# A change to a kernel

A Trainium2 kernel in Tile. Each change is traced through the code before it is run; then its result is given, and at the end why.

## The inputs

From the reference program:

~~~python
D_MODEL = 1024
BATCH = 1
SEQ = 1024
DEPTH = 1
N_DIFF_HEADS = 4
DIFF_HEAD_DIM = 64
DIFF_WIDTH = N_DIFF_HEADS * 2 * DIFF_HEAD_DIM
N_MLA_HEADS = 4
MLA_NOPE_DIM = 128
MLA_ROPE_DIM = 64
MLA_QK_DIM = MLA_NOPE_DIM + MLA_ROPE_DIM
MLA_V_DIM = 128
MLA_Q_RANK = 384
MLA_KV_RANK = 256
MLA_WIDTH = N_MLA_HEADS * MLA_V_DIM
MIX_WIDTH = DIFF_WIDTH + MLA_WIDTH
IN_WIDTH = 3 * DIFF_WIDTH + MLA_Q_RANK + MLA_KV_RANK + MLA_ROPE_DIM
IN_SPLITS = [DIFF_WIDTH, 2 * DIFF_WIDTH, 3 * DIFF_WIDTH,
             3 * DIFF_WIDTH + MLA_Q_RANK, 3 * DIFF_WIDTH + MLA_Q_RANK + MLA_KV_RANK]
D_FF = -(-8 * D_MODEL // (3 * 256)) * 256
N_MOD = 6
Q_BLOCK = 128
ROPE_THETA = 10000.0
EPS = 1e-6
kernel_name = "hybrid_diffattn_mla_adaln_block"
_drawn_inputs = setup_inputs
def setup_inputs(seed: int = 0) -> dict:
    key = jax.random.key(seed)
    ks = jax.random.split(key, 24)
    f32 = jnp.float32
    def w(k, fan_in, fan_out, mult=1.0):
        return jax.random.normal(k, (DEPTH, fan_in, fan_out), f32) * (fan_in ** -0.5) * mult
    def gain(k, n):
        return 1.0 + 0.1 * jax.random.normal(k, (DEPTH, n), f32)
    gate_offset = jnp.repeat(jnp.array([0.0, 0.0, 1.0, 0.0, 0.0, 1.0], f32), D_MODEL)
    return {
        "x": jax.random.normal(ks[0], (BATCH, SEQ, D_MODEL), f32),
        "c": jax.random.normal(ks[1], (BATCH, D_MODEL), f32),
        "w_ada": w(ks[2], D_MODEL, N_MOD * D_MODEL, 0.1),
        "b_ada": 0.02 * jax.random.normal(ks[3], (DEPTH, N_MOD * D_MODEL), f32) + gate_offset[None],
        "g_mix": gain(ks[4], D_MODEL),
        "w_in": w(ks[5], D_MODEL, IN_WIDTH),
        "lambda_q1": 0.1 * jax.random.normal(ks[6], (DEPTH, DIFF_HEAD_DIM), f32),
        "lambda_k1": 0.1 * jax.random.normal(ks[7], (DEPTH, DIFF_HEAD_DIM), f32),
        "lambda_q2": 0.1 * jax.random.normal(ks[8], (DEPTH, DIFF_HEAD_DIM), f32),
        "lambda_k2": 0.1 * jax.random.normal(ks[9], (DEPTH, DIFF_HEAD_DIM), f32),
        "g_diff_out": gain(ks[10], 2 * DIFF_HEAD_DIM),
        "g_q_lat": gain(ks[11], MLA_Q_RANK),
        "w_q_up": w(ks[12], MLA_Q_RANK, N_MLA_HEADS * MLA_QK_DIM),
        "g_kv_lat": gain(ks[13], MLA_KV_RANK),
        "w_kv_up": w(ks[14], MLA_KV_RANK, N_MLA_HEADS * (MLA_NOPE_DIM + MLA_V_DIM)),
        "w_out": w(ks[15], MIX_WIDTH, D_MODEL),
        "g_ffn": gain(ks[16], D_MODEL),
        "w_ffn_gate": w(ks[17], D_MODEL, D_FF),
        "w_ffn_up": w(ks[18], D_MODEL, D_FF),
        "w_ffn_down": w(ks[19], D_FF, D_MODEL),
        "g_final": 1.0 + 0.1 * jax.random.normal(ks[20], (D_MODEL,), f32),
    }
def setup_inputs(seed=0):
    import zlib
    import numpy as np
    out = dict(_drawn_inputs(seed))
    spreads = {}
    factors = {'lambda_q1': 200.0,
     'lambda_k2': 200.0,
     'g_q_lat': 6.939,
     'g_kv_lat': 4.117,
     'lambda_k1': 8.0}
    for name, (base, spread) in spreads.items():
        noise = np.random.default_rng([zlib.crc32(name.encode()), seed]).standard_normal(out[name].shape)
        drawn = base * np.exp(spread * noise) if base else spread * noise
        out[name] = __import__('jax').numpy.asarray(drawn.astype(out[name].dtype))
    for name, factor in factors.items():
        out[name] = (out[name] * factor).astype(out[name].dtype)
    return out
~~~

## The kernel

This version passes the check below. Parts that the changes do not touch are left out, as marked.

~~~python
from contextlib import ExitStack
import numpy as np
import concourse.bass as bass
import concourse.tile as tile
from concourse import mybir
F32 = mybir.dt.float32
F32R = mybir.dt.float32r
AF = mybir.ActivationFunctionType
ALU = mybir.AluOpType
P = 128
S = 1024
D = 1024
KT = 8
NF = 22
EPS = 1e-6
SLOPES = [0.25, 0.0625, 0.015625, 0.00390625]
MLA_SCALE = 192 ** -0.5
NBUF = 49
LT = 4
PD = 1
DSP = 2
ALLOW = [(6, 'rope'), (15, ('qup', 2)), (25, ('kvup', 1)), (34, None)]
SPILL = 'gpsimd'
DS = 4
ND = 2
LA = 5
PUMP = (2, 2)
LC = 1
KEEP = [(n, (0, b)) for n in ("qn", "kn", "qp") for b in range(2)]
LEAD = 2
COMB = lambda h, i: i < 5 or i%2
ND0 = 3
WOE = [('vector', 'gpsimd', None), ('vector', 'gpsimd', None), ('vector', 'gpsimd', None), ('vector', 'gpsimd', None), ('gpsimd', 'vector', None), ('gpsimd', 'vector', None), ('gpsimd', 'vector', None), ('gpsimd', 'vector', None)]
WOL = {-9: 0, -8: 1, -7: 2, -3: 3, 2: 5, 4: 7}
WOD = {1: [0], 3: [1], 5: [2]}
AL = {6: 0, 7: 2}
FILL0 = (1, 1, 1, 1)
LEAD2 = 4
GSP = 'gpsimd'
AHEAD = 4
DN = 4
LV = 2
NFILL = 20
GQ = 18
GK = 3
LA0 = 2
QRE = 'gpsimd'
ORD0 = [(1, 1), (0, 1), (0, 2), (1, 2), (0, 2), (0, 0), (0, 0), (0, 0), (1, 0), (1, 0), (1, 0), (1, 0)]
IT0 = (0, 4, 1, 2, 3, 5, 6, 7)
NLATE = 1
class Stream:
    def __init__(self, ahead):
        self.items = []
        self.index = {}
        self.d = 0
        self.p = 0
        self.ahead = ahead
        self.end = 0
    def allow(self, name=None):
        self.end = len(self.items) if name is None else self.index[name] + 1
    def add(self, name, dma, prep):
        self.index[name] = len(self.items)
        self.items.append((dma, prep))
    def load(self, n=1):
        for _ in range(n):
            if self.d < len(self.items):
                self.items[self.d][0]()
                self.d += 1
    def pump(self, n=1):
        for _ in range(n):
            if self.p >= self.end:
                return
            while self.d <= self.p:
                self.load()
            self.items[self.p][1]()
            self.p += 1
            while self.d < min(self.p + self.ahead, self.end):
                self.load()
    def need(self, name):
        self.end = max(self.end, self.index[name] + 1)
        while self.p <= self.index[name]:
            self.pump()
def emit(ctx, tc, a, out, dbg=None, rec=None):
    nc = rec or tc.nc
    con = ctx.enter_context(tc.tile_pool(name="con", bufs=1))
    sp = ctx.enter_context(tc.tile_pool(name="sp", bufs=1))
    sm = ctx.enter_context(tc.tile_pool(name="sm", bufs=1))
    pp = ctx.enter_context(tc.tile_pool(name="pp", bufs=1, space=bass.MemoryType.PSUM))
    dr = ctx.enter_context(tc.tile_pool(name="dr", bufs=1, space=bass.MemoryType.DRAM))
    cnt = [0]
    def nm(s):
        cnt[0] += 1
        return f"{s}_{cnt[0]}"
    def slot(shape, dt, name):
        n = nm(name)
        if rec:
            rec.alloc(n)
        return sp.tile([P] + list(shape), dt, name=n, tag="s", bufs=NBUF)
    def psd():
        return pp.tile([P, 2, 512], F32, name=nm("psd"), tag="d", bufs=ND)
    def psb():
        return pp.tile([P, 512], F32, name=nm("psb"), tag="b", bufs=8 - 2 * ND)
    def small(w, name, bufs=6):
        return sm.tile([P, w], F32, name=nm(name), tag=name, bufs=bufs)
    def f(ap):
        return ap.bitcast(F32)
    ld = nc.sync.dma_start
    mm = nc.tensor.matmul
    pin = tc.keep_in_program_order
    sd = getattr(nc, SPILL).dma_start
    deferred = []
    def defer(n, fn):
        deferred.append([n, fn])
    def tick():
        for e in deferred:
            e[0] -= 1
        ready = [e for e in deferred if e[0] <= 0]
        deferred[:] = [e for e in deferred if e[0] > 0]
        for e in ready:
            e[1]()
    def flush():
        while deferred:
            tick()
    def sub(eng, o, x, y):
        eng.tensor_tensor(out=o, in0=x, in1=y, op=ALU.subtract)
    def split(raw, hi, lo, eng=None, heng=None):
        if heng is None:
            nc.scalar.copy(hi, raw)
        else:
            heng.tensor_copy(hi, raw)
        sub(eng or nc.vector, lo, raw, f(hi))
    vecs = slot([1024], F32, "vecs")
    ld(out=vecs[:78, 0:128], in_=a["vecs"])
    ident = con.tile([P, P], F32, name="ident")
    ld(out=ident, in_=a["ident"])
    ones = con.tile([P, P], F32, name="ones")
    nc.vector.memset(ones, 1.0)
    mhalf = con.tile([P, 8], F32, name="mhalf")
    nc.vector.memset(mhalf, -0.5)
    warm = con.tile([P, 1], F32, name="warm")
    nc.scalar.activation(warm, ones[:, 0:1], AF.Silu)
    V = con.tile([P, 78], F32, name="V")
    V1 = con.tile([P, 48], F32, name="V1")
    cact = con.tile([P, 8], F32, name="cact")
    acol = con.tile([P, 2, 8], F32, name="acol")
    fcol = con.tile([P, 2, 8], F32, name="fcol")
    g08 = con.tile([P, 1], F32, name="g08")
    rsd = con.tile([P, 4, 8], F32, name="rsd")
    rs1 = con.tile([P, 4, 8], F32, name="rs1")
    neglam = con.tile([P, 1], F32, name="neglam")
    xr = {}
    def load_x(t):
        xr[t] = slot([1024], F32, "x")
        ld(out=xr[t], in_=a["x"][t * P:(t + 1) * P, :])
    tmp = psb()
    nc.tensor.transpose(tmp[:, 0:78], vecs[:78, 0:128], ident[:78, :78])
    nc.vector.tensor_copy(V, tmp[:, 0:78])
    nc.vector.tensor_scalar(out=V1, in0=V[:, 8:56], scalar1=1.0, scalar2=None, op0=ALU.add)
    nc.vector.tensor_scalar(out=g08, in0=V[:, 77:78], scalar1=0.8, scalar2=None, op0=ALU.mult)
    nc.scalar.activation(cact, V[:, 0:8], AF.Silu)
    def bcol(sec, j):
        return V[:, 8 + 8 * sec + j:9 + 8 * sec + j]
    def b1col(sec, j):
        return V1[:, 8 * sec + j:8 * sec + j + 1]
    def rstd_of(ss, n, w=1, out_=None):
        r = out_ if out_ is not None else small(w, "rstd")
        nc.gpsimd.tensor_scalar(out=r, in0=ss, scalar1=1.0 / n, scalar2=EPS, op0=ALU.mult, op1=ALU.add)
        nc.gpsimd.tensor_tensor(out=r, in0=r, in1=mhalf[:, 0:w], op=ALU.pow)
        return r
    adar = {}
    W = {}
    def load_ada(k):
        adar[k] = [slot([4, 256], F32, "ada") for _ in range(2)]
        for q in range(2):
            ld(out=adar[k][q], in_=a["ada_a"][k, :, q * 4:(q + 1) * 4, :])
    def ada_cols(k):
        acc = slot([2, 256], F32, "acc")
        for kt in range(8):
            src = adar[k][kt // 4][:, kt % 4, :]
            c = cact[:, kt:kt + 1]
            if kt < 2:
                nc.vector.tensor_scalar(out=acc[:, kt, :], in0=src, scalar1=c, scalar2=None, op0=ALU.mult)
            else:
                nc.vector.scalar_tensor_tensor(out=acc[:, kt % 2, :], in0=src, scalar=c, in1=acc[:, kt % 2, :],
                                               op0=ALU.mult, op1=ALU.add)
        nc.vector.tensor_tensor(out=acc[:, 0, :], in0=acc[:, 0, :], in1=acc[:, 1, :], op=ALU.add)
        ps = psb()
        for s in range(2):
            mm(ps[:, s:s + 1], lhsT=acc[:, 0, s * 128:(s + 1) * 128], rhs=ones[:, 0:1], start=True, stop=True)
        nc.vector.scalar_tensor_tensor(out=acol[:, 0, k:k + 1], in0=ps[:, 0:1], scalar=b1col(1, k),
                                       in1=V[:, 56 + k:57 + k], op0=ALU.add, op1=ALU.mult)
        nc.vector.tensor_tensor(out=acol[:, 1, k:k + 1], in0=ps[:, 1:2], in1=bcol(0, k), op=ALU.add)
        del adar[k]
    raws = {}
    def witem(st, name, src, shape, eng=None, split_=None, view=None):
        def dma():
            raws[name] = slot(shape, F32, "raw")
            ld(out=raws[name], in_=src)
        def prep():
            hi = slot(shape, F32R, "whi")
            lo = slot(shape, F32R, "wlo")
            split(raws[name], hi, lo, eng)
            W[name] = (hi, lo)
            del raws[name]
        st.add(name, dma, prep)
    load_ada(0)
    for t in range(4):
        load_x(t)
    st = Stream(3)
    win = a["w_in"]
    for k in range(8):
        st.add(("ada", k), (lambda k=k: load_ada(k)) if k else (lambda: None), lambda k=k: ada_cols(k))
        witem(st, ("s0", k), win[k * P:(k + 1) * P, 0:1024], [1024], nc.gpsimd)
    for t in range(4, 8):
        st.add(("x", t), lambda t=t: load_x(t), lambda t=t: x_norm(t))
    accs = {}
    def ada_items(sec, done):
        for kt in range(8):
            def dma(kt=kt):
                raws[("ad", sec, kt)] = slot([1024], F32, "adr")
                ld(out=raws[("ad", sec, kt)], in_=a["w_ada"][kt * P:(kt + 1) * P, sec * 1024:(sec + 1) * 1024])
            def prep(kt=kt):
                src = raws.pop(("ad", sec, kt))
                c = cact[:, kt:kt + 1]
                if kt == 0:
                    accs[sec] = slot([1024], F32, "acc")
                    nc.vector.tensor_scalar(out=accs[sec], in0=src, scalar1=c, scalar2=None, op0=ALU.mult)
                else:
                    nc.vector.scalar_tensor_tensor(out=accs[sec], in0=src, scalar=c, in1=accs[sec],
                                                   op0=ALU.mult, op1=ALU.add)
                if kt == 7:
                    acc = accs.pop(sec)
                    defer(3, lambda: done(acc))
            st.add(("ad", sec, kt), dma, prep)
    gbc = {}
    def row_bc(sec):
        def dma():
            raws[("gb", sec)] = slot([1024], F32, "gbr")
            ld(out=raws[("gb", sec)], in_=a["b_ada"][0:1, sec * 1024:(sec + 1) * 1024].to_broadcast([P, 1024]))
        st.add(("gb", sec), dma, lambda: None)
        def done(acc):
            g = slot([1024], F32, "gbc")
            br = raws.pop(("gb", sec))
            for n in range(2):
                ps = psb()
                pin(mm(ps, lhsT=ones, rhs=acc[:, n * 512:(n + 1) * 512], start=True, stop=True))
                nc.vector.tensor_tensor(out=g[:, n * 512:(n + 1) * 512], in0=ps, in1=br[:, n * 512:(n + 1) * 512], op=ALU.add)
            gbc[sec] = g
        ada_items(sec, done)
    def col_sec(sec, fin):
        def done(acc):
            ps = psb()
            for j in range(8):
                pin(mm(ps[:, j:j + 1], lhsT=acc[:, j * 128:(j + 1) * 128], rhs=ones[:, 0:1], start=True, stop=True))
            fin(ps)
        ada_items(sec, done)
    def fin_scf(ps):
        nc.vector.tensor_tensor(out=fcol[:, 0, :], in0=ps[:, 0:8], in1=V1[:, 32:40], op=ALU.add)
        nc.vector.tensor_tensor(out=fcol[:, 0, :], in0=fcol[:, 0, :], in1=V[:, 64:72], op=ALU.mult)
    def fin_shf(ps):
        nc.vector.tensor_tensor(out=fcol[:, 1, :], in0=ps[:, 0:8], in1=V[:, 32:40], op=ALU.add)
    row_bc(2)
    col_sec(4, fin_scf)
    for q in range(4):
        witem(st, ("dv", q), win[q * 256:(q + 1) * 256, 1024:1536].rearrange("(k p) n -> p k n", p=P), [2, 512], nc.gpsimd)
    for q in range(4):
        witem(st, ("lq", q), win[q * 256:(q + 1) * 256, 1536:1920].rearrange("(k p) n -> p k n", p=P), [2, 384])
    col_sec(3, fin_shf)
    row_bc(5)
    def load_tabs():
        raws["rope"] = slot([8, 2, 64], F32, "rope")
        ld(out=raws["rope"], in_=a["rope"])
    for q in range(3):
        n = 3 if q < 2 else 2
        witem(st, ("lk", q), win[q * 384:q * 384 + n * 128, 1920:2240].rearrange("(k p) n -> p k n", p=P), [n, 320])
    st.add("rope", load_tabs, lambda: None)
    for k in range(3):
        witem(st, ("qup", k), a["w_q_up"][k * P:(k + 1) * P, :], [768], nc.gpsimd)
    for k in range(2):
        witem(st, ("kvup", k), a["w_kv_up"][k * P:(k + 1) * P, :], [1024], nc.gpsimd)
    def x_norm(t):
        junk = slot([1024], F32, "junk")
        ss = small(1, "ss")
        nc.scalar.activation(junk, xr[t], AF.Square, accum_out=ss)
        r = rstd_of(ss, D)
        nc.vector.tensor_scalar(out=xr[t], in0=xr[t], scalar1=r, scalar2=None, op0=ALU.mult)
    hT = {}
    def make_h(hf, k):
        ps = psb()
        for t in range(4):
            nc.tensor.transpose(ps[:, t * 128:(t + 1) * 128], xr[hf * 4 + t][:, k * 128:(k + 1) * 128], ident)
        if k % 2 == 0:
            hT[hf, k // 2] = (slot([2, 512], F32R, "hh"), slot([2, 512], F32R, "hl"))
        hi, lo = (z[:, k % 2, :] for z in hT[hf, k // 2])
        tmp = slot([512], F32, "ht")
        nc.scalar.activation(tmp, ps, AF.Identity, scale=acol[:, 0, k:k + 1], bias=acol[:, 1, k:k + 1])
        split(tmp, hi, lo)
    def h_op(hf, k):
        hi, lo = hT[hf, k // 2]
        return hi[:, k % 2, :], lo[:, k % 2, :]
    def mm3(o, A, B, start, stop):
        (ah, al), (bh, bl) = A, B
        mm(o, lhsT=ah, rhs=bh, start=start, stop=False)
        mm(o, lhsT=ah, rhs=bl, start=False, stop=False)
        mm(o, lhsT=al, rhs=bh, start=False, stop=stop)
    scr = {}
    def scratch(name, shape):
        scr[name] = dr.tile(shape, F32, name="scr_" + name)
    scratch("q", [4, 2, P, 2, 512])
    scratch("k", [4, 2, P, 2, 512])
    scratch("dv", [4, 2, P, 2, 4, 128])
    scratch("mv", [4, 2, P, 2, 4, 128])
    scratch("qn", [4, 2, P, 2, 512])
    scratch("kn", [4, 2, P, 2, 512])
    scratch("qp", [2, 2, P, 2, 512])
    def evac(ps, scale, hi, lo):
        if scale == 1.0:
            nc.scalar.copy(hi, ps)
            sub(nc.vector, lo, ps, f(hi))
        else:
            nc.scalar.activation(hi, ps, AF.Copy, scale=scale)
            nc.vector.scalar_tensor_tensor(out=lo, in0=ps, scalar=scale, in1=f(hi), op0=ALU.mult, op1=ALU.subtract)
    def evac_qk(ps, m, hf):
        E = slot([2, 512], F32R, "E")
        h = m % 4
        evac(ps, -0.125 / SLOPES[h] if m < 4 else 1.0, E[:, 0, :], E[:, 1, :])
        def spill():
            q = scr["q" if m < 4 else "k"][h, hf].rearrange("(l r) m t -> l m r t", l=2)
            for l in range(2):
                sd(out=q[l], in_=f(E[:, l, :]))
        defer(DS, spill)
    st.need(("ada", 0))
    for t in range(4):
        x_norm(t)
    st.load(6)
    def g1(hf):
        d = [psd() for _ in range(2)]
        tgt = [d[m // 2][:, m % 2, :] for m in range(4)] + [psb(), psb()]
        def prep(k):
            if hf == 0:
                st.need(("s0", k))
            make_h(hf, k)
        prep(0)
        prep(1)
        for k in range(8):
            w = W["s0", k]
            for m in range(6):
                mm3(tgt[m], [z[:, m * 128:(m + 1) * 128] for z in w], h_op(hf, k), k == 0, k == 7)
            if k + 2 < 8:
                prep(k + 2)
            if hf or k >= 6:
                st.pump(2)
        last = []
        for m in range(6, 8):
            d2 = psb()
            last.append(d2)
            for k in range(8):
                mm3(d2, [z[:, m * 128:(m + 1) * 128] for z in W["s0", k]], h_op(hf, k), k == 0, k == 7)
            for e in range(3):
                evac_qk(tgt[(m - 6) * 3 + e], (m - 6) * 3 + e, hf)
                tick()
                st.pump(1)
        for m in range(6, 8):
            evac_qk(last[m - 6], m, hf)
            tick()
    st.ahead = 5
    st.allow(("ad", 2, 3))
    g1(0)
    st.need(("x", 7))
    st.ahead = 4
    st.allow(("dv", 3))
    g1(1)
    st.need(("dv", 3))
    st.allow(("ad", 5, 7))
    vt = {}
    def evac_v(ps, name, t):
        if t % 2 == 0:
            vt[name] = (slot([2, 512], F32R, "vh"), slot([2, 512], F32R, "vl"))
        hi, lo = vt[name]
        evac(ps, 1.0, hi[:, t % 2, :], lo[:, t % 2, :])
        if t % 2 == 0:
            return
        def spill():
            for l, z in ((0, hi), (1, lo)):
                for tt in range(2):
                    u = t - 1 + tt
                    sd(out=scr[name][:, u // 4, :, l, u % 4, :].rearrange("h p d -> p h d"),
                       in_=f(z[:, tt, :]).rearrange("p (h d) -> p h d", h=4))
        defer(DS, spill)
    ql = {}
    kvl = {}
    KB = {}
    lat = {}
    def lat_q(t):
        d = psb()
        for k in range(8):
            A = [z[:, (t % 4) * 128:(t % 4 + 1) * 128] for z in h_op(t // 4, k)]
            mm3(d[:, 0:384], A, [z[:, k % 2, :] for z in W["lq", k // 2]], k == 0, k == 7)
        n = slot([384], F32, "latq")
        ss = small(1, "ssq")
        nc.scalar.activation(n, d[:, 0:384], AF.Square, accum_out=ss)
        nc.scalar.activation(n, d[:, 0:384], AF.Copy, scale=rstd_of(ss, 384))
        lat["q", t] = n
    def lat_k(t):
        d = psb()
        for k in range(8):
            A = [z[:, (t % 4) * 128:(t % 4 + 1) * 128] for z in h_op(t // 4, k)]
            mm3(d[:, 0:320], A, [z[:, k % 3, :] for z in W["lk", k // 3]], k == 0, k == 7)
        n = slot([640], F32, "latk")
        ss = small(1, "ssk")
        nc.scalar.activation(n[:, 0:256], d[:, 0:256], AF.Square, accum_out=ss)
        rk = rstd_of(ss, 256)
        cs = raws["rope"][:, t, 0, :]
        sn = raws["rope"][:, t, 1, :]
        x = n[:, 512:576]
        nc.scalar.copy(x, d[:, 256:320])
        e = nc.gpsimd
        e.tensor_tensor(out=n[:, 384:448], in0=x, in1=cs, op=ALU.mult)
        e.tensor_tensor(out=n[:, 448:480], in0=x[:, 32:64], in1=sn[:, 0:32], op=ALU.mult)
        e.tensor_tensor(out=n[:, 480:512], in0=x[:, 0:32], in1=sn[:, 32:64], op=ALU.mult)
        for u in range(2):
            e.tensor_tensor(out=n[:, 256 + 64 * u:320 + 64 * u], in0=n[:, 384:448], in1=n[:, 448:512], op=ALU.add)
        nc.vector.tensor_scalar(out=n[:, 0:256], in0=d[:, 0:256], scalar1=rk, scalar2=None, op0=ALU.mult)
        lat["k", t] = n
    def lat_T(kind, hf):
        dst, n, col = (ql, 3, 72) if kind == "q" else (kvl, 2, 75)
        pair = None
        for c in range(3):
            ps = psb()
            for t in range(4):
                nc.tensor.transpose(ps[:, t * 128:(t + 1) * 128], lat[kind, hf * 4 + t][:, c * 128:(c + 1) * 128], ident)
# ... lines 432 to 447 left out
    def evac_E(ps, scale, name, idx):
        E = slot([2, 512], F32R, "E")
        evac(ps, scale, E[:, 0, :], E[:, 1, :])
        if (name, idx) in KEEP:
            op[(name,) + idx] = E
        else:
            defer(DS, lambda: sd(out=scr[name][idx], in_=f(E)))
    def up_feat(hf, h, name):
        d = psb()
        if name == "qn":
            n, c0, src, key = 3, h * 192, ql, "qup"
        else:
            n, c0, src, key = 2, h * 256, kvl, "kvup"
        for k in range(n):
            mm3(d, [z[:, c0:c0 + 128] for z in W[key, k]], src[hf, k], k == 0, k == n - 1)
        evac_E(d, -1.0 if name == "qn" else 1.0, name, (h, hf))
        tick()
    qr = {}
    def up_qpe(hf):
        for tt in range(4):
# ... lines 468 to 470 left out
            for k in range(3):
                A = [z[:, tt * 128:(tt + 1) * 128] for z in ql[hf, k]]
                B = [z.rearrange("p (h c) -> p h c", c=192)[:, :, 128:192] for z in W["qup", k]]
# ... lines 474 to 489 left out
    def up_qpe_T(hf):
        for hp in range(2):
            E = slot([2, 512], F32R, "qp")
# ... lines 493 to 505 left out
    def up_v(hf, tt):
        d = psb()
        for k in range(2):
            A = [z[:, tt * 128:(tt + 1) * 128] for z in kvl[hf, k]]
            B = [z.rearrange("p (h c) -> p h c", c=256)[:, :, 128:256] for z in W["kvup", k]]
            mm3(d, A, B, k == 0, k == 1)
        evac_v(d, "mv", hf * 4 + tt)
        tick()
    tabs = con.tile([P, 2, 1024], F32, name="tabs")
    pin(ld(out=tabs, in_=a["tabs"]))
    lam = slot([256], F32, "lam")
    ld(out=lam, in_=a["lam"].to_broadcast([P, 256]))
# ... lines 518 to 525 left out
    st2 = Stream(2)
    def row_item(key, src, sec, eng=nc.gpsimd, leng=None, heng=None):
        def dma():
            raws[key] = slot([1024], F32, "raw")
            ld(out=raws[key], in_=src)
        def prep():
            r = raws.pop(key)
            hi = slot([1024], F32R, "dhi")
            lo = slot([1024], F32R, "dlo")
            eng.tensor_tensor(out=r, in0=r, in1=gbc[sec], op=ALU.mult)
            split(r, hi, lo, leng, heng)
            W[key] = (hi, lo)
        st2.add(key, dma, prep)
    def down_item(fi):
        row_item(("down", fi), a["w_down"][fi * P:(fi + 1) * P, :], 5)
    def g_item(fi):
        witem(st2, ("g", fi), scr["g"][fi], [1024])
    for k in range(8):
        row_item(("wo", k), a["w_out"][k * P:(k + 1) * P, :], 2, *(e and getattr(nc, e) for e in WOE[k]))
    def ops_items(kind, c):
        key = (kind, c)
        def raw(u):
            def dma():
                raws[key, u] = slot([8, 128], F32, "raw")
                ld(out=raws[key, u], in_=a["w_" + kind][2 * c + u])
            return dma
        def pair(name, src):
            n = src.shape[1]
            hi = slot([n, 128], F32R, "whi")
            lo = slot([n, 128], F32R, "wlo")
            split(src, hi, lo)
            for z in range(n // 4):
                W[name[z], c, kind] = (hi[:, 4 * z:4 * z + 4, :], lo[:, 4 * z:4 * z + 4, :])
        def first():
            pair("12", raws[key, 0])
        def sums():
            r1, r2 = raws[key, 0], raws[key, 1]
            s = slot([8, 128], F32, "ssum")
            t = slot([8, 128], F32, "ssum")
            add = nc.gpsimd.tensor_tensor
            add(out=s[:, 0:4, :], in0=r2[:, 0:4, :], in1=r2[:, 4:8, :], op=ALU.add)
            sub(nc.gpsimd, s[:, 4:8, :], s[:, 0:4, :], r1[:, 0:4, :])
            pair("56", s)
            sub(nc.gpsimd, t[:, 0:4, :], r1[:, 0:4, :], r2[:, 0:4, :])
            sub(nc.gpsimd, t[:, 4:8, :], r1[:, 4:8, :], s[:, 4:8, :])
            raws[key, 2] = t
        def third():
            pair("73", raws.pop((key, 2)))
        def fourth():
            raws.pop((key, 0))
            r = raws.pop((key, 1))
            w = slot([8, 128], F32R, "w4")
            split(r[:, 4:8, :], w[:, 0:4, :], w[:, 4:8, :])
            W["4", c, kind] = (w[:, 0:4, :], w[:, 4:8, :])
        none = lambda: None
        return [(("A",) + key, raw(0), first), (("S",) + key, raw(1), sums), (("T",) + key, none, third),
                (("D",) + key, none, fourth)]
    NP = NF // 2
    KINDS = ("gate", "up")
    scratch("g", [NF, P, 1024])
    for c in range(NP):
        its = [it for kind in KINDS for it in ops_items(kind, c)]
        for z in IT0 if c == 0 else range(8):
            st2.add(*its[z])
    for fi in range(NF):
        down_item(fi)
        g_item(fi)
    def load_t(key, src):
        t = slot([2, 512], F32R, "op")
        if key[0] in "AQ":
            r = src[0:64] if key[0] == "A" else src[64:128]
            for u in range(2):
                ld(out=f(t[u * 64:(u + 1) * 64]), in_=r)
        else:
            ld(out=f(t), in_=src)
        op[key] = t
    def loads_of(kind, h, hf):
        r = []
        if kind == "D":
            r.append(lambda: load_t(("A", h, hf), scr["q"][h, hf]))
            for b in range(hf + 1):
                r.append(lambda b=b: load_t(("K", h, b), scr["k"][h, b]))
            r.insert(1, lambda: load_t(("Q", h, hf), scr["q"][h, hf]))
            for b in range(hf + 1):
                r.append(lambda b=b: load_t(("DV", h, b), scr["dv"][h, b].rearrange("p l t d -> p l (t d)")))
        else:
            if h % 2 == 0 and ("qp", (h // 2, hf)) not in KEEP:
                r.append(lambda: load_t(("qp", h // 2, hf), scr["qp"][h // 2, hf]))
            for n in ("qn", "kn"):
                if (n, (h, hf)) not in KEEP:
                    r.append(lambda n=n: load_t((n, h, hf), scr[n][h, hf]))
            r.append(lambda: load_t(("MV", h, hf), scr["mv"][h, hf].rearrange("p l t d -> p l (t d)")))
        return r
    MG = {}
    su = {}
    PT = {}
    def softmax_in(n, src, L, tab, scale, st_, m):
        s, nb, rs = st_["s"][m], st_["nb"], st_["rs"]
        nc.vector.tensor_tensor_reduce(out=s, in0=src, in1=tab, op0=ALU.add, op1=ALU.min, scale=scale, scalar=3.0e38,
                                       accum_out=nb[:, m:m + 1])
        nc.scalar.activation(s, s, AF.Exp, bias=nb[:, m:m + 1], scale=-1.0, accum_out=rs[:, m:m + 1])
    def score_parts(n, unit):
        kind, h, i = unit
        L = 128 * (i + 1)
        hq, qo = i // 4, (i % 4) * 128
        w = 2 if kind == "D" else 1
        e = {"L": L, "nb": small(w, "nb"), "rs": small(w, "rs"), "rr": small(w, "rr")}
        su[n] = e
        if kind == "D":
# ... lines 635 to 638 left out
            else:
                e["s"] = [slot([1024], F32, "s")[:, :L] for _ in range(2)]
            def part(m):
                dd = d if L <= 512 else psd()
                for b in range(hq + 1):
                    w = min(512, L - 512 * b)
                    o = dd[:, m if L <= 512 else b, :w]
                    k = op["K", h, b][:, m, :w]
                    mm(o, lhsT=op["A", h, hq][:, m, qo:qo + 128], rhs=k, start=True, stop=False)
                    mm(o, lhsT=op["Q", h, hq][:, m, qo:qo + 128], rhs=k, start=False, stop=True)
                src = d[:, m, :L] if L <= 512 else dd.rearrange("p a b -> p (a b)")[:, :L]
                softmax_in(n, src, L, tabs[:, 0, 896 - 128 * i:1024], SLOPES[h], e, m)
            return [lambda: part(0), lambda: part(1)]
        e["s"] = [slot([1024], F32, "s")[:, :L]]
        def part():
            dd = psd() if hq else psb()
            for b in range(hq + 1):
# ... lines 656 to 667 left out
    def mid(n, unit):
        e = su[n]
        kind, h, i = unit
        nc.vector.reciprocal(e["rr"], e["rs"])
        if kind == "D":
            nc.vector.tensor_scalar(out=e["nb"][:, 0:1], in0=e["rs"][:, 0:1], scalar1=e["rr"][:, 1:2], scalar2=neglam,
                                    op0=ALU.mult, op1=ALU.mult)
            nc.gpsimd.tensor_copy(rs1[:, h, i:i + 1], e["rr"][:, 0:1])
        else:
            nc.gpsimd.tensor_scalar(out=e["s"][0], in0=e["s"][0], scalar1=e["rr"][:, 0:1], scalar2=1.0,
                                    op0=ALU.mult, op1=ALU.mult)
    def comb(n, unit):
        e = su[n]
        if unit[0] == "D":
            if COMB(unit[1], unit[2]):
                nc.vector.scalar_tensor_tensor(out=e["s"][0], in0=e["s"][1], scalar=e["nb"][:, 0:1], in1=e["s"][0],
                                               op0=ALU.mult, op1=ALU.add)
            else:
                nc.gpsimd.tensor_scalar(out=e["s"][1], in0=e["s"][1], scalar1=e["nb"][:, 0:1], scalar2=1.0, op0=ALU.mult,
                                        op1=ALU.mult)
                nc.gpsimd.tensor_tensor(out=e["s"][0], in0=e["s"][0], in1=e["s"][1], op=ALU.add)
    def t_parts(n, unit):
# ... lines 690 to 692 left out
        for g in range(i // 4 + 1):
            def part(g=g):
                kbs = list(range(4 * g, min(4 * g + 4, i + 1)))
                nk = len(kbs)
# ... lines 697 to 715 left out
        for kb in range(last + 1):
# ... lines 717 to 727 left out
        hi, lo = (MG[g, hf][:, l, c0:c0 + 256] for l in range(2))
# ... lines 729 to 733 left out
        nc.scalar.activation(hi, o, AF.Copy, scale=g08)
# ... lines 735 to 750 left out
    def grp(kind, h, hf):
        return [(kind, h, 4 * hf + i) for i in range(4)]
    def zipped(x, y):
        r = []
        for i in range(max(len(x), len(y))):
            r += x[i:i + 1] + y[i:i + 1]
        return r
# ... lines 758 to 775 left out
    NU = len(units)
    NS = NU + LT + 2
# ... lines 778 to 784 left out
    def step(n, LA):
        k = 0
        while loads and (loads[0][0] <= n or (k < 2 and loads[0][0] <= n + LA)):
            loads.pop(0)[1]()
            k += 1
        sc = score_parts(n, units[n]) if n < NU else []
        tp = t_parts(n - LT, units[n - LT]) if LT <= n < NU + LT else []
        for z in range(2):
            if z < len(tp):
                tp[z]()
            if z == 0 and 1 <= n < NU + 1:
                mid(n - 1, units[n - 1])
            if z < len(sc):
                sc[z]()
        if LC <= n < NU + LC:
            comb(n - LC, units[n - LC])
        if LT + 1 <= n < NU + LT + 1:
            kind, h, i = units[n - LT - 1]
            if i % 2 == 1:
                pv(kind, h, i // 2)
            su.pop(n - LT - 1)
        tick()
# ... lines 807 to 809 left out
    def heads(o, hds, n, t):
        hf, c0 = t // 4, (t % 4) * 128
        for z, hd in enumerate(hds):
            L_ = [MG[hd, hf][:, l, c0:c0 + 128] for l in range(2)]
            mm3(o, L_, [y[:, n * 512:(n + 1) * 512] for y in W["wo", hd]], z == 0, z == len(hds) - 1)
    def wout_d(t):
        r = x1[t] = slot([1024], F32, "x1")
        ld(out=r, in_=a["x"][t * P:(t + 1) * P, :])
        for hd in range(4):
            for n in range(2):
                o = psb()
                heads(o, [hd], n, t)
                rn = r[:, n * 512:(n + 1) * 512]
                nc.vector.scalar_tensor_tensor(out=rn, in0=o, scalar=rsd[:, hd, t:t + 1], in1=rn, op0=ALU.mult, op1=ALU.add)
    done = 0
    for t in range(8):
        d = psb()
        for k in range(8):
            A = [z[:, (t % 4) * 128:(t % 4 + 1) * 128] for z in h_op(t // 4, k)]
            mm3(d, A, [z[:, k % 2, :] for z in W["dv", k // 2]], k == 0, k == 7)
            if k % 2:
                st.pump(PD)
        evac_v(d, "dv", t)
        tick()
    st.need(("lq", 3))
    fill = []
    for t in range(8):
        fill.append((3.8, lambda t=t: lat_q(t)))
        if t == 4:
            fill.append((1.3, lambda: lat_T("q", 0)))
    for t in range(8):
        fill.append((3.2, lambda t=t: (st.need(("lk", 2)), st.need("rope"), lat_k(t))))
        if t == 0:
            fill.append((1.3, lambda: lat_T("q", 1)))
        if t == 4:
            fill.append((1.3, lambda: lat_T("k", 0)))
    for hf in range(2):
        fill.append((4.0, lambda hf=hf: (st.need(("qup", 2)), up_qpe(hf))))
        for h in range(4):
            fill.append((1.95, lambda hf=hf, h=h: up_feat(hf, h, "qn")))
        fill.append((1.7, lambda hf=hf: up_qpe_T(hf)))
        if hf == 0:
            fill.append((1.3, lambda: lat_T("k", 1)))
    nq = len(fill)
    for hf in range(2):
        for h in range(4):
            fill.append((1.3, lambda hf=hf, h=h: (st.need(("kvup", 1)), up_feat(hf, h, "kn"))))
        for tt in range(4):
            fill.append((1.3, lambda hf=hf, tt=tt: up_v(hf, tt)))
    tq = sum(x[0] for x in fill[:nq])
    tk = sum(x[0] for x in fill[nq:])
    at = 0.0
    n0 = done
    for z, (cost, fn) in enumerate(fill):
        fn()
        for q, name in ALLOW:
            if z == q:
                st.allow(name)
        st.pump(PUMP[0] if z < nq else PUMP[1])
        tick()
        at += cost
        goal = n0 + (GQ - n0) * at / tq if at < tq else GQ + GK * (at - tq) / tk
        while done < min(NFILL, int(goal)):
            step(done, LA0)
            done += 1
    while st.p < st.end:
        st.pump()
    W.clear()
    for n in range(done, NS):
        step(n, LA)
        if n - NU in WOL:
            st2.need(("wo", WOL[n - NU]))
        for t in WOD.get(n - NU, []):
            wout_d(t)
    flush()
    st2.need(("wo", 7))
    def wout_m(t):
        r = x1[t]
        d = psd()
        for n in range(2):
            heads(d[:, n, :], range(4, 8), n, t)
        nc.vector.tensor_tensor(out=r, in0=d.rearrange("p a b -> p (a b)"), in1=r, op=ALU.add)
    scratch("x1", [8, P, 1024])
    def norm2(t):
        n = xn[t] = slot([1024], F32, "xn")
        ss = small(1, "ss")
        nc.scalar.activation(n, x1[t], AF.Square, accum_out=ss)
        nc.vector.tensor_scalar(out=n, in0=x1[t], scalar1=rstd_of(ss, D), scalar2=None, op0=ALU.mult)
        sd(out=scr["x1"][t], in_=x1.pop(t))
    A = {}
    sa = {}
    def act(h, z, jp):
        s = sa[h, z, jp] = slot([2, 512], F32, "ht")
        for j in range(2):
            k = 4 * z + 2 * jp + j
            ps = psb()
            for t in range(4):
                nc.tensor.transpose(ps[:, t * 128:(t + 1) * 128], xn[h * 4 + t][:, k * 128:(k + 1) * 128], ident)
            nc.scalar.activation(s[:, j, :], ps, AF.Identity, scale=fcol[:, 0, k:k + 1], bias=fcol[:, 1, k:k + 1])
    def aop(n, jp, src):
        hi, lo = A[n, jp] = (slot([2, 512], F32R, "ah"), slot([2, 512], F32R, "al"))
        split(src, hi, lo)
    def half0(z, jp):
        act(0, z, jp)
        aop("12"[z], jp, sa[0, z, jp])
    def half1(jp):
        act(1, 0, jp)
        act(1, 1, jp)
        a11, a21, a12, a22 = sa[0, 0, jp], sa[0, 1, jp], sa[1, 0, jp], sa[1, 1, jp]
        t2 = slot([2, 512], F32, "ta")
        sa["t2", jp] = t2
        sub(nc.vector, a11, a12, a11)
        sub(nc.vector, t2, a22, a11)
        aop("6", jp, t2)
        sub(nc.gpsimd, a12, a22, a12)
        sub(nc.gpsimd, a21, a21, t2)
        aop("5", jp, a11)
    def rest(n, jp):
        aop(n, jp, sa[{"7": (1, 0), "3": (1, 1), "4": (0, 1)}[n] + (jp,)])
    def ahead(name, lead=LEAD):
        z = min(st2.index[name] + lead, len(st2.items) - 1)
        st2.ahead = AHEAD
        st2.end = max(st2.end, min(z + 1 + AHEAD, len(st2.items)))
        while st2.p <= z:
            st2.pump()
    fill = [lambda z=z, jp=jp: half0(z, jp) for z in range(2) for jp in range(2)]
    def more(n):
        for _ in range(n):
            if fill:
                fill.pop(0)()
# ... lines 940 to 954 left out
    def product(n, c, kind):
        o = psb()
        for k in range(4):
            mm3(o, [z[:, k, :] for z in W[n, c, kind]], [z[:, k % 2, :] for z in A[n, k // 2]], k == 0, k == 3)
        del W[n, c, kind]
        return o
    def gu(c, kind, res):
# ... lines 962 to 964 left out
        C = [slot([2, 512], F32, "cf") for _ in range(2)]
        res[kind] = C
        def prod(item, n):
            ahead((item, kind, c))
            return product(n, c, kind)
        def add(o, x, y):
            nc.vector.tensor_tensor(out=o, in0=x, in1=y, op=ALU.add)
        def fin(x, y, f_, t):
            o = C[f_][:, t, :]
            add(o, x, y)
            if up:
                g = res["gate"][f_][:, t, :]
                nc.gpsimd.tensor_tensor(out=g, in0=g, in1=o, op=ALU.mult)
                if (f_, t) in ((1, 0), (0, 1)):
                    getattr(nc, GSP).dma_start(out=scr["g"][2 * c + f_], in_=res["gate"][f_].rearrange("p a b -> p (a b)"))
            else:
                nc.scalar.activation(o, o, AF.Silu)
# ... lines 982 to 998 left out
    def down(fs, t, last):
        c0 = t * 128
        L_ = [[g[:, c0:c0 + 128] for g in W["g", fi]] for fi in fs]
        r = x1[t]
        if not last or t < 7:
# ... lines 1004 to 1008 left out
            if not last:
                return
            o = slot([1024], F32, "o")
            ss = small(1, "ss")
            nc.scalar.activation(o, r, AF.Square, accum_out=ss)
            rs = rstd_of(ss, D)
            def scale():
                nc.vector.scalar_tensor_tensor(out=o, in0=r, scalar=rs, in1=gbc["fin"], op0=ALU.mult, op1=ALU.mult)
                ld(out=out[t * P:(t + 1) * P, :], in_=o)
            late.append(scale)
            if t < 7 - NLATE:
                late.pop(0)()
            return
        o = slot([1024], F32, "o")
        ss = small(2, "rs")
        for n in range(2):
            d = psb()
            c = slice(n * 512, (n + 1) * 512)
            for z, fi in enumerate(fs):
# ... lines 1028 to 1030 left out
            if n == 0:
                nc.gpsimd.tensor_tensor(out=r[:, c], in0=r[:, c], in1=gbc["fin"][:, c], op=ALU.mult)
        for fn in late:
            fn()
        nc.vector.tensor_tensor(out=ss[:, 0:1], in0=ss[:, 0:1], in1=ss[:, 1:2], op=ALU.add)
        rs = rstd_of(ss[:, 0:1], D)
        nc.scalar.activation(o[:, 0:512], r[:, 0:512], AF.Copy, scale=rs)
        nc.vector.scalar_tensor_tensor(out=o[:, 512:], in0=r[:, 512:], scalar=rs, in1=gbc["fin"][:, 512:], op0=ALU.mult,
                                       op1=ALU.mult)
        for n in range(2):
            c = slice(n * 512, (n + 1) * 512)
            (ld if n else ld)(out=out[t * P:(t + 1) * P, c], in_=o[:, c])
    order = ORD0
    for c in range(NP):
        res = {}
        gen = [gu(c, kind, res) for kind in KINDS]
        for w, m in order if c == 0 else [(0, 0)] * 6 + [(1, 0)] * 6:
            next(gen[w])
            more(m)
    A.clear()
    gbc["fin"] = slot([1024], F32, "gfin")
    ld(out=gbc["fin"], in_=a["g_final"].to_broadcast([P, 1024]))
    ahead(("g", 1), 2)
    for t in range(8):
        x1[t] = slot([1024], F32, "x1")
        ld(out=x1[t], in_=scr["x1"][t])
    for c in range(NP):
        for t in range(8):
            ahead(("g", 2 * c + 1), min(t, LEAD2))
            down((2 * c, 2 * c + 1), t, c == NP - 1)
        for z in range(2):
            del W["g", 2 * c + z], W["down", 2 * c + z]
_INS = ["x", "vecs", "ident", "ada_a", "w_ada", "b_ada", "w_in", "rope", "w_q_up", "w_kv_up", "tabs", "lam", "w_out",
        "w_gate", "w_up", "w_down", "g_final"]
def layout(inputs):
# ... lines 1066 to 1072 left out
    wa = g["w_ada"][0]
    sec = wa.reshape(8, 128, 6, 8, 128)
    r["ada_a"] = np.stack([sec[:, :, 1], sec[:, :, 0]], 3).transpose(2, 1, 0, 3, 4).reshape(8, 128, 8, 256)
    r["w_ada"] = wa
    r["b_ada"] = g["b_ada"]
    r["w_in"] = g["w_in"][0]
    inv = np.float32(10000.0) ** (-np.arange(0, 64, 2, dtype=np.float32) / np.float32(64))
    ang = np.arange(S, dtype=np.float32)[:, None] * inv[None]
    cos, sin = np.cos(ang), np.sin(ang)
    tab = np.stack([np.concatenate([cos, cos], 1), np.concatenate([-sin, sin], 1)], 1).astype(np.float32)
    r["rope"] = tab.reshape(8, 128, 2, 64).transpose(1, 0, 2, 3)
    r["w_q_up"] = g["w_q_up"][0]
    r["w_kv_up"] = g["w_kv_up"][0]
    rel = np.arange(P)[:, None] + 896 - np.arange(S)[None, :]
    r["tabs"] = np.stack([np.where(rel >= 0, rel, 1.0e30), np.where(rel >= 0, 0.0, 1.0e30)], 1).astype(np.float32)
    r["lam"] = np.concatenate([g["lambda_q1"], g["lambda_k1"], g["lambda_q2"], g["lambda_k2"]], 1)
# ... lines 1089 to 1092 left out
    r["g_final"] = g["g_final"].reshape(1, 1024)
    return {n: np.ascontiguousarray(r[n]) for n in _INS}
def kernel(**inputs):
    import concourse.bacc as bacc
# ... lines 1097 to 1099 left out
    for n, v in layout(inputs).items():
        arrays[f"in_{n}_dram"] = v
        a[n] = nc.dram_tensor(f"in_{n}_dram", v.shape, mybir.dt.from_np(v.dtype), kind="ExternalInput").ap()
    out = nc.dram_tensor("out_0_dram", (S, D), F32, kind="ExternalOutput").ap()
# ... lines 1104 to 1108 left out
~~~

## The check

Each version is built for the chip and then run in the instruction-level simulator with its race detector on. The run must end, and the outputs must be finite and agree with the reference within bounds. A version can fail by a data race, a semaphore race, a deadlock, NaN or inf, wrong values, a read of memory that it has not written, or a refusal by the build. The simulator fills memory that was never written with NaN and refuses most reads of bytes that still belong to an earlier tile. Tile gives a tile its slot at its first write; tiles of one tag take their slots in the order in which the code first writes them, while other ready work may be reordered; a deadlock over slots is found when the kernel is built. The race detector takes semaphore waits and drains, with what follows from them, as order. Queue order serves between TensorE's matmuls and transposes, except in the row-tile case below; on another engine it does not order a compute instruction's write after an earlier compute instruction's read, whatever the distance. It also counts as data races, when nothing orders them, two engines on one PSUM bank and 32-partition quadrant, reads included; two matmuls from different row tiles of one tiling mode into one bank and quadrant; and two Pool instructions in which different Q7 cores both read or both write the same 16 partitions, the cores being counted from each operand's start partition. A wait on an engine's compute instruction covers its earlier compute instructions. Most reads of SBUF or PSUM bytes last written under another tensor's name are refused, padding included.

## Change 1, to the kernel above

~~~diff
--- before.py
+++ after.py
@@ -19,12 +19,12 @@
 LT = 4
 PD = 1
 DSP = 2
-ALLOW = [(6, 'rope'), (15, ('qup', 2)), (25, ('kvup', 1)), (34, None)]
+ALLOW = [(0, 'rope'), (8, ('qup', 2)), (14, ('kvup', 1)), (34, None)]
 SPILL = 'gpsimd'
 DS = 4
 ND = 2
 LA = 5
-PUMP = (2, 2)
+PUMP = (1, 1)
 LC = 1
 KEEP = [(n, (0, b)) for n in ("qn", "kn", "qp") for b in range(2)]
 LEAD = 2
@@ -174,19 +174,20 @@
         for q in range(2):
             ld(out=adar[k][q], in_=a["ada_a"][k, :, q * 4:(q + 1) * 4, :])
     def ada_cols(k):
-        acc = slot([2, 256], F32, "acc")
+        ps = psb()
+        part = [ps[:, 0:256], ps[:, 256:512]]
+        acc = small(256, "acc", 2)
         for kt in range(8):
             src = adar[k][kt // 4][:, kt % 4, :]
             c = cact[:, kt:kt + 1]
             if kt < 2:
-                nc.vector.tensor_scalar(out=acc[:, kt, :], in0=src, scalar1=c, scalar2=None, op0=ALU.mult)
+                nc.vector.tensor_scalar(out=part[kt], in0=src, scalar1=c, scalar2=None, op0=ALU.mult)
             else:
-                nc.vector.scalar_tensor_tensor(out=acc[:, kt % 2, :], in0=src, scalar=c, in1=acc[:, kt % 2, :],
+                nc.vector.scalar_tensor_tensor(out=acc if kt == 7 else part[kt % 2], in0=src, scalar=c, in1=part[kt % 2],
                                                op0=ALU.mult, op1=ALU.add)
-        nc.vector.tensor_tensor(out=acc[:, 0, :], in0=acc[:, 0, :], in1=acc[:, 1, :], op=ALU.add)
-        ps = psb()
+        nc.vector.tensor_tensor(out=acc, in0=acc, in1=part[0], op=ALU.add)
         for s in range(2):
-            mm(ps[:, s:s + 1], lhsT=acc[:, 0, s * 128:(s + 1) * 128], rhs=ones[:, 0:1], start=True, stop=True)
+            mm(ps[:, s:s + 1], lhsT=acc[:, s * 128:(s + 1) * 128], rhs=ones[:, 0:1], start=True, stop=True)
         nc.vector.scalar_tensor_tensor(out=acol[:, 0, k:k + 1], in0=ps[:, 0:1], scalar=b1col(1, k),
                                        in1=V[:, 56 + k:57 + k], op0=ALU.add, op1=ALU.mult)
         nc.vector.tensor_tensor(out=acol[:, 1, k:k + 1], in0=ps[:, 1:2], in1=bcol(0, k), op=ALU.add)
@@ -215,6 +216,7 @@
         st.add(("x", t), lambda t=t: load_x(t), lambda t=t: x_norm(t))
     accs = {}
     def ada_items(sec, done):
+        its = []
         for kt in range(8):
             def dma(kt=kt):
                 raws[("ad", sec, kt)] = slot([1024], F32, "adr")
@@ -231,13 +233,13 @@
                 if kt == 7:
                     acc = accs.pop(sec)
                     defer(3, lambda: done(acc))
-            st.add(("ad", sec, kt), dma, prep)
+            its.append((("ad", sec, kt), dma, prep))
+        return its
     gbc = {}
     def row_bc(sec):
         def dma():
             raws[("gb", sec)] = slot([1024], F32, "gbr")
             ld(out=raws[("gb", sec)], in_=a["b_ada"][0:1, sec * 1024:(sec + 1) * 1024].to_broadcast([P, 1024]))
-        st.add(("gb", sec), dma, lambda: None)
         def done(acc):
             g = slot([1024], F32, "gbc")
             br = raws.pop(("gb", sec))
@@ -246,38 +248,41 @@
                 pin(mm(ps, lhsT=ones, rhs=acc[:, n * 512:(n + 1) * 512], start=True, stop=True))
                 nc.vector.tensor_tensor(out=g[:, n * 512:(n + 1) * 512], in0=ps, in1=br[:, n * 512:(n + 1) * 512], op=ALU.add)
             gbc[sec] = g
-        ada_items(sec, done)
+        its = ada_items(sec, done)
+        return its[:6] + [(("gb", sec), dma, lambda: None)] + its[6:]
     def col_sec(sec, fin):
         def done(acc):
             ps = psb()
             for j in range(8):
                 pin(mm(ps[:, j:j + 1], lhsT=acc[:, j * 128:(j + 1) * 128], rhs=ones[:, 0:1], start=True, stop=True))
             fin(ps)
-        ada_items(sec, done)
+        return ada_items(sec, done)
     def fin_scf(ps):
         nc.vector.tensor_tensor(out=fcol[:, 0, :], in0=ps[:, 0:8], in1=V1[:, 32:40], op=ALU.add)
         nc.vector.tensor_tensor(out=fcol[:, 0, :], in0=fcol[:, 0, :], in1=V[:, 64:72], op=ALU.mult)
     def fin_shf(ps):
         nc.vector.tensor_tensor(out=fcol[:, 1, :], in0=ps[:, 0:8], in1=V[:, 32:40], op=ALU.add)
-    row_bc(2)
-    col_sec(4, fin_scf)
+    def load_tabs():
+        raws["rope"] = slot([8, 2, 64], F32, "rope")
+        ld(out=raws["rope"], in_=a["rope"])
     for q in range(4):
         witem(st, ("dv", q), win[q * 256:(q + 1) * 256, 1024:1536].rearrange("(k p) n -> p k n", p=P), [2, 512], nc.gpsimd)
     for q in range(4):
         witem(st, ("lq", q), win[q * 256:(q + 1) * 256, 1536:1920].rearrange("(k p) n -> p k n", p=P), [2, 384])
-    col_sec(3, fin_shf)
-    row_bc(5)
-    def load_tabs():
-        raws["rope"] = slot([8, 2, 64], F32, "rope")
-        ld(out=raws["rope"], in_=a["rope"])
+    for it in row_bc(2):
+        st.add(*it)
     for q in range(3):
         n = 3 if q < 2 else 2
         witem(st, ("lk", q), win[q * 384:q * 384 + n * 128, 1920:2240].rearrange("(k p) n -> p k n", p=P), [n, 320])
     st.add("rope", load_tabs, lambda: None)
     for k in range(3):
         witem(st, ("qup", k), a["w_q_up"][k * P:(k + 1) * P, :], [768], nc.gpsimd)
+    for it in col_sec(4, fin_scf):
+        st.add(*it)
     for k in range(2):
         witem(st, ("kvup", k), a["w_kv_up"][k * P:(k + 1) * P, :], [1024], nc.gpsimd)
+    for it in col_sec(3, fin_shf):
+        st.add(*it)
     def x_norm(t):
         junk = slot([1024], F32, "junk")
         ss = small(1, "ss")
@@ -292,9 +297,8 @@
         if k % 2 == 0:
             hT[hf, k // 2] = (slot([2, 512], F32R, "hh"), slot([2, 512], F32R, "hl"))
         hi, lo = (z[:, k % 2, :] for z in hT[hf, k // 2])
-        tmp = slot([512], F32, "ht")
-        nc.scalar.activation(tmp, ps, AF.Identity, scale=acol[:, 0, k:k + 1], bias=acol[:, 1, k:k + 1])
-        split(tmp, hi, lo)
+        nc.scalar.activation(ps, ps, AF.Identity, scale=acol[:, 0, k:k + 1], bias=acol[:, 1, k:k + 1])
+        split(ps, hi, lo)
     def h_op(hf, k):
         hi, lo = hT[hf, k // 2]
         return hi[:, k % 2, :], lo[:, k % 2, :]
@@ -327,7 +331,7 @@
         def spill():
             q = scr["q" if m < 4 else "k"][h, hf].rearrange("(l r) m t -> l m r t", l=2)
             for l in range(2):
-                sd(out=q[l], in_=f(E[:, l, :]))
+                nc.scalar.dma_start(out=q[l], in_=f(E[:, l, :]))
         defer(DS, spill)
     st.need(("ada", 0))
     for t in range(4):
@@ -364,14 +368,14 @@
             evac_qk(last[m - 6], m, hf)
             tick()
     st.ahead = 5
-    st.allow(("ad", 2, 3))
+    st.allow(("dv", 1))
     g1(0)
     st.need(("x", 7))
     st.ahead = 4
-    st.allow(("dv", 3))
+    st.allow(("lq", 3))
     g1(1)
     st.need(("dv", 3))
-    st.allow(("ad", 5, 7))
+    st.allow(("ad", 2, 7))
     vt = {}
     def evac_v(ps, name, t):
         if t % 2 == 0:
@@ -384,7 +388,7 @@
             for l, z in ((0, hi), (1, lo)):
                 for tt in range(2):
                     u = t - 1 + tt
-                    sd(out=scr[name][:, u // 4, :, l, u % 4, :].rearrange("h p d -> p h d"),
+                    (nc.scalar.dma_start if name == "dv" else sd)(out=scr[name][:, u // 4, :, l, u % 4, :].rearrange("h p d -> p h d"),
                        in_=f(z[:, tt, :]).rearrange("p (h d) -> p h d", h=4))
         defer(DS, spill)
     ql = {}
@@ -583,10 +587,15 @@
     NP = NF // 2
     KINDS = ("gate", "up")
     scratch("g", [NF, P, 1024])
+    late_ada = row_bc(5)
     for c in range(NP):
         its = [it for kind in KINDS for it in ops_items(kind, c)]
         for z in IT0 if c == 0 else range(8):
             st2.add(*its[z])
+        if c >= 1:
+            for _ in range(2):
+                if late_ada:
+                    st2.add(*late_ada.pop(0))
     for fi in range(NF):
         down_item(fi)
         g_item(fi)
@@ -1047,6 +1056,7 @@
         for w, m in order if c == 0 else [(0, 0)] * 6 + [(1, 0)] * 6:
             next(gen[w])
             more(m)
+            tick()
     A.clear()
     gbc["fin"] = slot([1024], F32, "gfin")
     ld(out=gbc["fin"], in_=a["g_final"].to_broadcast([P, 1024]))
~~~

### Trace

1. Hunks in order.
- `ALLOW` and `PUMP`: new thresholds on `st`, and one pump per fill entry.
- `ada_cols`: partial sums move from an `sp` slot into one PSUM bank (`part[0]` is columns 0 to 255, `part[1]` is 256 to 511). A new tile `small(256, "acc", 2)` appears in pool `sm`.
- `ada_items`, `row_bc`, `col_sec`: they return lists, which are placed elsewhere in `st`. Section 5 moves to `st2`.
- `make_h`: the `ht` slot goes, and the activation works in place in PSUM.
- `evac_qk` and the `dv` part of `evac_v`: the spill DMAs move to the scalar queue.
- `st.allow` targets change around `g1`.
- `late_ada`: two items after each c from 1.
- `tick()` is added in the gate/up loop.

2. Thresholds and order of `st`. The stream now runs ada/s0, x 4..7, dv, lq, ad2 0..5, gb2, ad2 6..7, lk, rope, qup, ad4, kvup, ad3. Does any consumer come before its item? `lat_q` comes after `st.need(("lq", 3))`. `lat_k` calls `st.need(("lk", 2))` and `st.need("rope")`, `up_qpe` is preceded by need of qup 2, and the kn entries need kvup 1. With one pump per entry, `need` pumps the rest at the call. Entry 34 allows everything, and `while st.p < st.end: st.pump()` finishes ad3 before `W.clear()`. Order holds at the first, a middle and the last entry.

3. `ada_cols` operands. At kt=0 and 1, `tensor_scalar` writes `part[kt]` from SBUF. At kt=2..6, `scalar_tensor_tensor` reads `src` (SBUF) and `part[kt % 2]` (PSUM). At kt=7 it reads `part[1]` and writes `acc`. The last add reads `acc` (SBUF) and `part[0]` (PSUM). Is there ever a second PSUM tensor input, which the Trainium skill says is read as zeros? No: every instruction has at most one, and the writes are fp32. The even sums 0,2,4,6 end in `part[0]` and the odd ones 1,3,5 plus 7 in `acc`, so the total is complete.

4. Do the matmuls into `ps[:, 0:1]` and `ps[:, 1:2]` overwrite `part[0]` too early? They take `lhsT=acc[...]`, written by the add that last reads `part[0]`, so a true dependency orders them after it. Both use `start=True`, and neither accumulates onto the other. No fault in this bank.

5. Space of the new tile. The removed `acc` was one of the 49 shared slots, so no bytes return: `NBUF = 49` is unchanged and other names still set the tag's maximum. `small(256, "acc", 2)` opens a new tag in `sm`: 256 × 4 = 1024 bytes, two buffers, 2048 bytes per partition. Does it fit? The sum per partition:
- `sp`: 49 × 4096 = 200704. The maximum is a 1024-element fp32 tile such as `slot([1024], F32, "x")`.
- `con`: tabs 8192, ident 512, ones 512, mhalf 32, warm 4, V 312, V1 192, cact 32, acol 64, fcol 64, g08 4, rsd 128, rs1 128, neglam 4. Together 10180 unpadded; padded to 32 bytes (warm 32, V 320, g08 32, neglam 32) it is 10272.
- `sm` before: tags ss, rstd, ssq, ssk, nb, rs, rr, six buffers each. Unpadded 6 × (4 × 4 + 3 × 8) = 240; padded 7 × 6 × 32 = 1344.

6. Totals. Before: 200704 + 10272 + 1344 = 212320 padded, or 211124 unpadded. The Trainium skill's SBUF page gives 224 KiB active less 16 KiB of descriptor scratch, about 208 KiB, or 212992 bytes. The passing version fits with 672 bytes left when padded (1868 unpadded). After: 214368 padded, 1376 over; unpadded 213172, still 180 over. The pools all enter `ctx` and live together, so no pool gives back bytes for this tile. Left-out lines could only add tiles to these pools. Two 1 KiB buffers do not fit, and allocation is refused before anything runs.

7. `make_h`. `nc.scalar.activation(ps, ps, ...)` is elementwise in place, fp32 in PSUM. `split(ps, hi, lo)` then has `nc.scalar.copy` read PSUM, and the vector subtract reads `ps` with `f(hi)` in SBUF. `eng` is None, so GpSimd never sees PSUM. Could ScalarE and VectorE collide in the bank? The subtract needs `hi` from the scalar copy, so it follows both scalar accesses; Tile tracks the same-bank pair as well.

8. Banks under `psb`. There are 8 − 2 × 2 = 4 buffers. In `g1(0)` two are held by `tgt[4]` and `tgt[5]`, leaving two for the `ada_cols` and `make_h` tiles. Each of those is released by vector work that needs no later bank, so no cycle appears at k=2 or k=7.

9. Spills on the scalar queue. `f(E[:, l, :])` is float32 to a float32 DRAM tile, so no cast is asked of HWDGE. Reads back through `ld` depend on the same DRAM tiles, which Tile orders.

10. Section 5. `late_ada` has 9 items, taken two each at c=1..4 and one at c=5. Its `done` waits three ticks, given by the new `tick()`, 12 per c. `gbc[5]` is first read by the `down` preps, queued after c=10, so it is written well before. `raws[("gb", 5)]` is loaded before `("ad", 5, 7)`. Nothing is missing here.

11. Weighing. Arithmetic, operand rules and stream order close. The byte total does not: the new `sm` tag exceeds the partition by 180 bytes even without padding. It would be met first, during the build and on every schedule. The remaining doubt is the exact allocator limit, which the skill gives as approximately 208 KiB. The forecast is a refusal for lack of SBUF space.

Verdict before the run: the build refuses it (chance of passing: 21 in 100).

### Result

The version was refused by the build.

~~~text
ValueError: Not enough space for pool "sm" with 3.6875 kb per partition, max_allocated=0 in MemoryType.SB. There was 1.8125 kb per partition left
  Pool allocated at kernel.py:87
  line 1114, in kernel: with tile.TileContext(nc) as tc, ExitStack() as ctx:
~~~

## Trying a fix

Steps 5 and 6 found this: pool "sm" wants 3.6875 kb (3776 bytes) against 1.8125 kb (1856 bytes) left. Without the 2048 bytes of `small(256, "acc", 2)` it needs 1728 and fits. The sum needs existing bytes: `src` of `kt == 7`, dead after that instruction.

~~~diff
--- before.py
+++ after.py
@@ -177,5 +177,5 @@
         ps = psb()
         part = [ps[:, 0:256], ps[:, 256:512]]
-        acc = small(256, "acc", 2)
+        acc = adar[k][1][:, 3, :]
         for kt in range(8):
             src = adar[k][kt // 4][:, kt % 4, :]
~~~

The new tag disappears, so `sm` needs 1728 of 1856 bytes, and no slot is added. At `kt == 7` the output equals `in0` element for element, and the last add is in place as well. The second `ada` slot now lives until both matmuls, as the old `acc` slot did. The remaining risk is a slot or bank deadlock from the moved streams, which the early refusal hid; left-out lines prevent a full count. Chance of passing: 66 in 100.

The patched version deadlocked.

~~~text
DeadlockException: Deadlock detected!
Tile ll_314_1848 (needed by I-1850, InstTensorScalarPtr from kernel.py::446) is waiting for a slot of tag 's' of pool 'sp' (bufs=49); all of that tag's slots are held by gbc_191_1217, hh_124_690, hh_128_726, hh_146_808, hh_154_870, hh_38_186, hh_54_270, hh_70_372, hh_84_470, hl_125_691, hl_129_727, hl_147_809, hl_155_871, hl_39_187, hl_55_271, hl_71_373, hl_85_471, latk_294_1782, lh_251_1567, lh_313_1847, ll_252_1568, lx_255_1583, mg_310_1837, op_229_1456, op_239_1507, op_240_1510, op_256_1586, op_270_1669, op_299_1799, op_300_1802, pth_307_1814, ptl_308_1815, raw_286_1733, rope_208_1353, s_26 [cut]
Tile psb_330_1915 (needed by I-1916, InstMatmult from kernel.py::708) is waiting for a slot of tag 'b' of pool 'pp' (bufs=4); all of that tag's slots are held by psb_312_1842, psb_315_1851, psb_316_1858, psb_320_1870.
[cut]
~~~

### A second try, on top of the first

The first fault is gone: `sm` now fits, and the slot deadlock it hid shows. The message, cut after `s_26`, says `ll_314_1848` finds all 49 slots held. The names suggest `lat_T("q", 1)`, likely: only `latk_294_1782` is held as a `latk`, and every `hh` and `hl` tile awaits further `lat_k` calls. That is fill entry 10. `ALLOW` admits `("qup", 2)` after entry 8, so two pumps leave four `qup` weight tiles and one prefetched raw, likely `raw_286_1733`: five slots, though the first reader is entry 19. The passing kernel admitted them at 15, after `lat_k(3)` freed the first half's eight tiles. `kvup` at 14 has the same slip, now with section 4 ahead of it, and must stay above `qup`. Both thresholds must return; the early `rope` stays.

~~~diff
--- before.py
+++ after.py
@@ -20,5 +20,5 @@
 PD = 1
 DSP = 2
-ALLOW = [(0, 'rope'), (8, ('qup', 2)), (14, ('kvup', 1)), (34, None)]
+ALLOW = [(0, 'rope'), (15, ('qup', 2)), (25, ('kvup', 1)), (34, None)]
 SPILL = 'gpsimd'
 DS = 4
~~~

Entry 10 gets five slots back. `gbc[5]` is no longer live there, so entries 10 to 24 hold fewer slots than the passing kernel. From 25, four raws and one `acc` stand against four `kvup` tiles and `gbc[5]`: equal. `need` still delivers `kvup` at entry 32. The open risks are section 3 after entry 34 and section 5 in the gate/up loop, whose slot peaks rest on left-out lines. Chance of passing: 64 in 100.

The patched version passed the check.

The build accepts both edits and the check passes, though not on a chip. The patch cures both refusals and gives up the earlier prefetch of `qup`, section 4 and `kvup`. Reading `ll_314_1848` as `lat_T("q", 1)` rests partly on left-out lines. "Both thresholds must return" is too strong: no run tested 15 or 25 alone. For delivery alone, `kvup` need not "stay above `qup`": `need` raises `end` at entry 32.

## Why change 1 failed

A pool has to fit the bytes left in the partition; the first message reports the bytes wanted and the bytes left. The old accumulator cost `sm` nothing, since it shared tag `s`.

A second rule decides the rest: a tile that finds all `bufs` slots of its tag held must wait, and the build finds a deadlock when no holder can finish its uses without that tile or one of the same tag written after it. The second message reports such a wait. The old threshold of 15 kept the `qup` tiles out of entry 10 by starting the `qup` loads after `lat_k(3)`.

On a chip. The build refuses this version, so no program exists and nothing reaches a chip.

The trace in hindsight. Steps 5 and 6 decided the first refusal; no step foresaw the second.

Step 5's "padded 7 × 6 × 32 = 1344" is too small: the message implies 1728. The 384 bytes of difference equal twelve 32-byte buffers, likely in left-out lines.

In step 6, "672 bytes left when padded" should be 128, and "1376 over" should be 1920. Its sum counted only printed tiles and took the page's approximate 208 KiB as the limit. Of the 544 bytes between the two counts, 384 are the missing `sm` buffers; the printed lines do not explain the other 160. Its unpadded floor of 180 over recomputes correctly, and so do the padded `con` 10272 and `sp` 200704.

Step 2 checked that each item precedes its consumer, but not how many slots the items hold once loaded and prepared early. Step 11's "The byte total does not" close therefore named only the first of two faults. Step 8 counted banks of tag `b` in `g1`, and no step counted tag `s` through the fill entries.

The patched version keeps the operand changes of steps 3, 4 and 7, the scalar-queue spills of step 9 and the late section 5 of step 10, and it passes.

To carry over. When a temporary moves from a shared tag to a tag of its own in a nearly full SBUF, add its padded bytes per partition × `bufs` to that pool and count no saving from the old tag while its `bufs` and largest tile stay the same. When a prefetch threshold moves earlier, count the slots its tiles hold from the new point until their last use, beside every tile there that cannot be released first.
